# A change to a kernel

A Trainium2 kernel in Tile. Each change is traced through the code before it is run; then its result is given, and at the end why.

## The inputs

From the reference program:

~~~python
D_MODEL = 1024
BATCH = 1
SEQ = 256
DEPTH = 2
CTX_LEN = 256
GRID_W = 64
EPS = 1e-6
HALF = 0.5
D_FF = 2816
N_ADA = 9
CONV_CH = 384
CONV_K = 31
N_HEADS = 8
Q_LORA = 384
KV_LORA = 256
QK_NOPE = 64
QK_ROPE = 32
V_DIM = 64
ROPE_AXIS = QK_ROPE // 2
ROPE_BASE = 10000.0
ATTN_SCALE = (QK_NOPE + QK_ROPE) ** -0.5
Q_BLOCK = 128
FOURIER_GROUPS = 4
FOURIER_GROUP_CH = 128
FOURIER_WIDTH = FOURIER_GROUPS * FOURIER_GROUP_CH
MIX_WIDTH = 2 * CONV_CH + Q_LORA + KV_LORA + QK_ROPE + FOURIER_WIDTH
N_BRANCH = 3
kernel_name = 'hybrid_conv_mla_fourier_dit_block'
~~~

The reference program's inputs, by name, type and shape:

~~~text
x: float32 [1, 256, 1024]
c: float32 [1, 1024]
ctx: float32 [1, 256, 1024]
c_ctx: float32 [1024]
w_ada: float32 [2, 1024, 9216]
b_ada: float32 [2, 9216]
g_ffn1: float32 [2, 1024]
w1_ffn1: float32 [2, 1024, 2816]
w3_ffn1: float32 [2, 1024, 2816]
w2_ffn1: float32 [2, 2816, 1024]
g_mix: float32 [2, 1024]
w_in: float32 [2, 1024, 1952]
w_dw: float32 [2, 31, 384]
b_dw: float32 [2, 384]
ln_g_conv: float32 [2, 384]
ln_b_conv: float32 [2, 384]
w_pw_conv: float32 [2, 384, 1024]
b_pw_conv: float32 [2, 1024]
g_qnorm: float32 [2, 384]
w_uq: float32 [2, 384, 768]
g_kvnorm: float32 [2, 256]
w_ukv: float32 [2, 256, 1024]
w_o_mla: float32 [2, 512, 1024]
w_fourier: float32 [2, 512, 1024]
b_fourier: float32 [2, 1024]
w_bgate: float32 [2, 1024, 3072]
b_bgate: float32 [2, 3072]
w_out: float32 [2, 1024, 1024]
g_ffn2: float32 [2, 1024]
w1_ffn2: float32 [2, 1024, 2816]
w3_ffn2: float32 [2, 1024, 2816]
w2_ffn2: float32 [2, 2816, 1024]
g_final: float32 [1024]
~~~

## The kernel

This version passes the check below. Parts that the changes do not touch are left out, as marked.

~~~python
from contextlib import ExitStack
import numpy as np
import concourse.bass as bass
import concourse.tile as tile
from concourse import mybir
from concourse.masks import make_identity
F32 = mybir.dt.float32
F32R = mybir.dt.float32r
AF = mybir.ActivationFunctionType
ALU = mybir.AluOpType
PSUM = bass.MemoryType.PSUM
P = 128
D = 1024
KD = D // P
S = 256
T = 2 * S
DEPTH = 2
DFF = 2816
MF = DFF // P
MH = MF // 2
NH = 8
NOPE = 64
ROPE = 32
QKD = NOPE + ROPE
VD = 64
CONV_CH = 384
CONV_K = 31
Q_LORA = 384
KV_LORA = 256
FG = 4
FW = 512
EPS = 1e-6
SCALE = QKD ** -0.5
LAT, CTX = 0, 1
BLK = 8
_ROT = np.array([a * 16 + (1 - b) * 8 + c for a in range(2) for b in range(2) for c in range(8)])
_O_CONV, _O_CQ = 0, 2 * CONV_CH
_O_CKV = _O_CQ + Q_LORA
_O_KR = _O_CKV + KV_LORA
_O_F = _O_KR + ROPE
Z_ORDER = ["a0", "t0", "a1", "t1", "a2", "t2", "ckv0", "ckv1", "kr", "cq0", "cq1", "cq2"]
def _vec_layout():
    at, n = {}, 0
    for name, w in [
        ("g_ffn1", 8), ("g_mix", 8), ("g_ffn2", 8), ("b_ada", 72), ("b_dw", 3), ("w_dw", 93),
        ("ln_g", 3), ("ln_b", 3), ("b_pw", 8), ("g_q", 3), ("g_kv", 2), ("b_four", 8), ("b_bg", 24),
    ]:
        at[name] = (n, w)
        n += w
    return at, n
VEC, NVEC = _vec_layout()
def _blocks_of(w, cols=None):
    k, m = w.shape
    return w.reshape(k // P, P, m // P, P).transpose(2, 0, 1, 3)
def _pack_layer(i, l):
    seq = {}
    def put(name, blocks):
        b = np.asarray(blocks).reshape(-1, P, P)
        out = []
        for g in range(0, len(b), BLK):
            part = b[g : g + BLK]
            out.append(part.transpose(1, 0, 2).reshape(P, -1))
        seq[name] = out
    for f in ("ffn1", "ffn2"):
# ... lines 65 to 103 left out
def _pack_ada(i, l):
    w = i["w_ada"][l].reshape(D, 9, KD, P)
    return np.ascontiguousarray(w.transpose(1, 2, 3, 0)[2 if l == 0 else 0 :])
def _pack_ada_first(i):
    w = i["w_ada"][0].reshape(4, 2, P, 9, 4, 2, P)[:, :, :, :2]
    return np.ascontiguousarray(w.transpose(4, 0, 2, 1, 5, 3, 6)).reshape(4, 4, P, D)
def _cols(v):
    return v.reshape(-1, P).T
def _pack_vecs(i, l):
    out = np.zeros((P, NVEC), np.float32)
    def put(name, a):
        at, w = VEC[name]
        out[:, at : at + w] = a
    for k, n in [("g_ffn1", "g_ffn1"), ("g_mix", "g_mix"), ("g_ffn2", "g_ffn2"), ("b_ada", "b_ada"), ("b_dw", "b_dw"),
                 ("ln_g", "ln_g_conv"), ("ln_b", "ln_b_conv"), ("b_pw", "b_pw_conv"), ("g_q", "g_qnorm"),
                 ("g_kv", "g_kvnorm"), ("b_four", "b_fourier"), ("b_bg", "b_bgate")]:
        put(k, _cols(i[n][l]))
    w = i["w_dw"][l].reshape(CONV_K, 3, P).transpose(2, 1, 0).reshape(P, 93)
    put("w_dw", w)
    return out
def _constants():
# ... lines 125 to 133 left out
    col = np.tile(np.arange(64, dtype=np.float32), rows)
    inv = (1.0 / (np.float32(10000.0) ** (np.arange(8, dtype=np.float32) * np.float32(2.0) / np.float32(16.0)))).astype(np.float32)
    ar, ac = row[:, None] * inv, col[:, None] * inv
    a = np.concatenate([ar, ar, ac, ac], axis=1).astype(np.float32)
    sign = np.tile(np.repeat([-1.0, 1.0], 8), 2)
    rope = np.zeros((P, S), np.float32)
    rope[NOPE : NOPE + ROPE] = np.cos(a.astype(np.float64)).T
    rope[NOPE + ROPE :] = (np.sin(a.astype(np.float64)) * sign).T
    rope[:NOPE] = 1.0
    ctx = np.zeros((P, S), np.float32)
    ctx[:QKD] = 1.0
    return four, np.concatenate([rope, ctx], axis=1)
class Kern:
    def __init__(self, ctx, tc, nc, ap, offs):
        self.tc, self.nc, self.ap, self.offs = tc, nc, ap, offs
        pool = lambda name, bufs, **k: ctx.enter_context(tc.tile_pool(name=name, bufs=bufs, **k))
        self.cp = pool("const", 1)
        self.rawp = pool("raw", 3)
        self.whp = pool("wh", 5)
        self.wlp = pool("wl", 5)
        self.bp = pool("blk", 1)
        self.sp = pool("small", 3)
        self.pmm = pool("pmm", 8, space=PSUM)
        self.n = 0
        self.ahead = {}
        self.later = []
    BUFS = {"hid": 26, "kq": 4, "kt": 4, "tmp": 6, "cv": 3, "sq": 6, "ptmp": 2}
    def blk(self, tag, shape=(P, T), dt=F32, **k):
        self.n += 1
        return self.bp.tile(list(shape), dt, tag=tag, name=f"{tag}_{self.n}", bufs=self.BUFS[tag])
    def pair(self, dt=F32R):
        t = self.blk("kq", (P, 2, T), dt)
        return t[:, 0], t[:, 1]
    def small(self, shape, tag):
        self.n += 1
        return self.sp.tile(list(shape), F32, tag=tag, name=f"{tag}_{self.n}")
    def mm(self):
        self.n += 1
        return self.pmm.tile([P, T], F32, tag="mm", name=f"mm_{self.n}")
    def load(self, l, name, g):
        return self.ahead.pop((l, name, g), None) or self.fetch(l, name, g)
    def prefetch(self, *groups):
        for key in groups:
            self.ahead[key] = self.fetch(*key)
    def fetch(self, l, name, g):
        nc = self.nc
        off, ncol = self.offs[l][name][g]
        self.n += 1
        raw = self.rawp.tile([P, ncol], F32, tag="raw", name=f"raw_{self.n}", padded_shape=[P, 1024])
        src = self.ap[f"w{l}"][off : off + P * ncol].rearrange("(p n) -> p n", p=P)
        nc.sync.dma_start(out=raw, in_=src)
        return self.split_w(raw, ncol)
    def split_w(self, raw, ncol):
        nc = self.nc
        self.n += 1
        wh = self.whp.tile([P, ncol], F32R, tag="wh", name=f"wh_{self.n}", padded_shape=[P, 1024])
        wl = self.wlp.tile([P, ncol], F32R, tag="wl", name=f"wl_{self.n}", padded_shape=[P, 1024])
        a = nc.scalar.copy(out=wh, in_=raw)
        b = nc.vector.tensor_sub(out=wl, in0=raw, in1=wh.bitcast(F32))
        self.split = a.ins, b.ins
        return wh, wl
    def blocks(self, l, name, first=0):
        for g in range(first, len(self.offs[l][name])):
            ncol = self.offs[l][name][g][1]
            wh, wl = self.load(l, name, g)
            for b in range(ncol // P):
                yield wh[:, b * P : (b + 1) * P], wl[:, b * P : (b + 1) * P]
    def acc(self, *sums):
        nc = self.nc
        n = len(sums[0][1])
        for k in range(n):
            for out, terms in sums:
                (lh, ll), (rh, rl) = terms[k]
                nc.tensor.matmul(out, lh, rh, start=k == 0, stop=False)
                nc.tensor.matmul(out, lh, rl, start=False, stop=False)
                nc.tensor.matmul(out, ll, rh, start=False, stop=k == n - 1)
                self.pass_by(3 * rh.shape[-1])
    def after(self, cols, key, f):
        self.later.append([cols, key, f])
    def pass_by(self, cols):
        for e in list(self.later):
            e[0] -= cols
            if e[0] <= 0 and e in self.later:
                self.later.remove(e)
                e[2]()
    def need(self, key):
        while True:
            es = [e for e in self.later if e[1] == key]
            if not es:
                return
            for e in es:
                self.later.remove(e)
                e[2]()
    def split_from(self, src, hi, lo):
        self.nc.scalar.copy(out=hi, in_=src)
        self.nc.vector.tensor_sub(out=lo, in0=src, in1=hi.bitcast(F32))
    def add_square(self, acc, src):
        sq = self.blk("sq", (P, S))
        self.nc.scalar.activation(out=sq, in_=src, func=AF.Square)
        if acc is None:
            return sq
        self.nc.vector.tensor_add(out=acc, in0=acc, in1=sq)
        return acc
    def roots(self, accs, n, d):
        nc, nb = self.nc, n // P
        ps = self.mm()
        for tb in range(nb):
            for i, acc in enumerate(accs):
                nc.tensor.matmul(ps[:, tb : tb + 1], acc[:, tb * P : (tb + 1) * P], self.ones[:, 0:1], start=i == 0, stop=i == len(accs) - 1)
        with self.tc.high_priority():
            ms = self.small([P, 4], "ms")
            nc.vector.tensor_scalar(out=ms[:, :nb], in0=ps[:, :nb], scalar1=1.0 / d, scalar2=EPS, op0=ALU.mult, op1=ALU.add)
            r = self.small([P, 4], "r")
            nc.gpsimd.tensor_tensor(out=r[:, :nb], in0=ms[:, :nb], in1=self.mhalf[:, :nb], op=ALU.pow)
            diag = self.blk("sq", (P, S)) if n == S else self.blk("tmp")
            for tb in range(nb):
                nc.vector.tensor_scalar_mul(diag[:, tb * P : (tb + 1) * P], self.ident, r[:, tb : tb + 1])
        return ps, diag
    def spread(self, ps, diag, n):
        self.nc.tensor.matmul(ps[:, :n], self.ones, diag[:, :n], start=True, stop=True)
        return ps[:, :n]
    def rstd_of(self, accs, d):
        return self.spread(*self.roots(accs, S, d), S)
    def scale_only(self, kb, a, b):
        nc = self.nc
        h, hi, lo = self.h[kb][:, :S], self.uh[kb], self.ul[kb]
        bc = b[:, kb : kb + 1].to_broadcast([P, 2])
        nc.scalar.copy(out=hi[:, S : S + 2], in_=bc)
        nc.vector.tensor_sub(out=lo[:, S : S + 2], in0=bc, in1=hi[:, S : S + 2].bitcast(F32))
        nc.scalar.activation(out=hi[:, :S], in_=h, func=AF.Copy, scale=a[:, kb : kb + 1])
        nc.vector.scalar_tensor_tensor(out=lo[:, :S], in0=h, scalar=a[:, kb : kb + 1], in1=hi[:, :S].bitcast(F32), op0=ALU.mult, op1=ALU.subtract)
    SUMS, ROOTS = 4500, 6500
    def chain(self, key, accs, n, d, use, wait=1):
        def root():
            ps, diag = self.roots(accs, n, d)
            def rest():
                r = self.spread(ps, diag, n)
                with self.tc.high_priority():
                    use(r)
            self.after(wait * self.ROOTS, key, rest)
        self.after(wait * self.SUMS, key, root)
    def norm_mod(self, s, accs, a, b):
        def use(r):
            for kb in range(KD):
                self.modulate(s, kb, r, a, b)
        self.chain(("u", s), accs, S, D, use)
    def modulate(self, s, kb, r, a, b):
        nc = self.nc
        cs = slice(s * S, (s + 1) * S)
        y = self.blk("sq", (P, S))
        nc.vector.scalar_tensor_tensor(out=y, in0=self.h[kb][:, cs], scalar=a[:, kb : kb + 1], in1=r, op0=ALU.mult, op1=ALU.mult)
        hi, lo = self.uh[kb][:, cs], self.ul[kb][:, cs]
        if kb % 3 == 2:
            nc.scalar.activation(out=y, in_=y, func=AF.Identity, bias=b[:, kb : kb + 1])
            nc.scalar.copy(out=hi, in_=y)
            nc.gpsimd.tensor_sub(out=lo, in0=y, in1=hi.bitcast(F32))
        else:
            nc.scalar.activation(out=hi, in_=y, func=AF.Identity, bias=b[:, kb : kb + 1])
            nc.vector.scalar_tensor_tensor(out=lo, in0=y, scalar=b[:, kb : kb + 1], in1=hi.bitcast(F32), op0=ALU.add, op1=ALU.subtract)
    def u(self, kb, cols):
        return self.uh[kb][:, cols], self.ul[kb][:, cols]
    def ada_steps(self, todo):
        nc = self.nc
        cb = []
        for s in (LAT, CTX):
            t = self.blk("kt", (P, D))
            nc.sync.dma_start(out=t, in_=self.ap["crow"][s : s + 1, :].to_broadcast([P, D]))
            cb.append(t)
        for t in cb:
            nc.scalar.activation(out=t, in_=t, func=AF.Silu)
        junk = self.blk("kt", (P, D))
        for l, p in todo:
            m = self.mod[l % 2][p]
            streams = [LAT] if l == DEPTH - 1 and p > 4 else [LAT, CTX]
            for b in range(KD):
                raw = self.blk("kq", (P, D))
                nc.gpsimd.dma_start(out=raw, in_=self.ap[f"ada{l}"][p - (2 if l == 0 else 0), b])
                for s in streams:
                    nc.vector.scalar_tensor_tensor(
                        out=junk, in0=raw, scalar=1.0, in1=cb[s], op0=ALU.mult, op1=ALU.mult, accum_out=m[:, s, b : b + 1]
                    )
                if b < KD - 1:
                    yield
            bv = self.vec(l, "b_ada")[:, p * KD : (p + 1) * KD]
            for s in streams:
                nc.vector.tensor_add(out=m[:, s], in0=m[:, s], in1=bv)
                if p in (1, 4, 7):
                    g = self.vec(l, {1: "g_ffn1", 4: "g_mix", 7: "g_ffn2"}[p])
                    nc.vector.scalar_tensor_tensor(out=m[:, s], in0=m[:, s], scalar=1.0, in1=g, op0=ALU.add, op1=ALU.mult)
                if p in (2, 8):
                    nc.vector.tensor_scalar_mul(m[:, s], m[:, s], 0.5)
            yield
    def start_ada(self, todo):
        self.bg = self.ada_steps(todo)
        self.bg_rate = KD * len(todo) / (2 * MH + 2 * KD - 4)
        self.bg_due = 0.0
    def finish_ada(self):
        for _ in self.bg:
            pass
    def lead_in(self):
        nc = self.nc
        sums = self.blk("tmp")
        nc.scalar.activation(out=sums, in_=self.h[0], func=AF.Square)
        for kb in range(1, KD):
            sq = self.blk("tmp")
            nc.scalar.activation(out=sq, in_=self.h[kb], func=AF.Square)
            nc.vector.tensor_add(out=sums, in0=sums, in1=sq)
        shift, scale = self.mod[0][0], self.mod[0][1]
        bsh = self.vec(0, "b_ada")[:, :KD]
        bsc = self.cp.tile([P, KD], F32, name="bsc")
        nc.vector.tensor_scalar_add(bsc, self.vec(0, "b_ada")[:, KD : 2 * KD], 1.0)
        gain = self.vec(0, "g_ffn1")
        ps = [[self.mm(), self.mm()] for _ in range(2)]
        ws = []
        def product(m, ks):
            for j in range(2):
                wh, wl = ws[m][j]
                for k in ks:
                    c = slice(k * P, (k + 1) * P)
                    for i, (w, x) in enumerate(((wh, self.uh[k]), (wh, self.ul[k]), (wl, self.uh[k]))):
                        nc.tensor.matmul(ps[m][j], w[:, c], x, start=k == 0 and i == 0, stop=k == KD - 1 and i == 2)
        def sums_of(q):
            pa = self.mm()
            for part in range(4):
                raw = self.blk("kq", (P, D))
                nc.sync.dma_start(out=raw, in_=self.ap["ada_first"][q, part])
                for k2 in range(2):
                    kb = 2 * part + k2
                    for j in range(4):
                        c = k2 * 4 * P + j * P
                        nc.tensor.matmul(pa[32 * j : 32 * j + 32, :P], self.cs[:, kb, :], raw[:, c : c + P], start=kb == 0, stop=kb == KD - 1)
            return pa
        def vectors(q, pa):
            row = self.blk("sq", (P, S))
            nc.scalar.copy(out=row[:, :P], in_=pa[:, :P])
            nc.tensor.transpose(pa[:, P : 2 * P], row[:, :P], self.ident)
            for j in range(2):
                kb = 2 * q + j
                c = slice(kb, kb + 1)
                at = P + 64 * j
                nc.vector.tensor_scalar(out=scale[:, :, kb], in0=pa[:, at + 32 : at + 34], scalar1=bsc[:, c], scalar2=gain[:, c], op0=ALU.add, op1=ALU.mult)
                nc.vector.tensor_scalar(out=shift[:, :, kb], in0=pa[:, at : at + 2], scalar1=bsh[:, c], scalar2=None, op0=ALU.add)
            for j in range(2):
                for s in (LAT, CTX):
                    self.modulate(s, 2 * q + j, rs[s], scale[:, s], shift[:, s])
        def weights(m):
            ws.append([self.fetch(0, "ffn1_in", 2 * m + j) for j in range(2)])
        def vectors_after_weights(q, pa):
            a, b = self.split
            with self.tc.issue_after(a), self.tc.issue_after(b):
                vectors(q, pa)
        pa = sums_of(0)
        r = self.spread(*self.roots([sums], T, D), T)
        rs = [r[:, :S], r[:, S:]]
        weights(0)
        vectors_after_weights(0, pa)
        pa = sums_of(1)
        weights(1)
        vectors_after_weights(1, pa)
        product(0, (0, 1))
        product(1, (0, 1))
        vectors(2, sums_of(2))
        product(0, (2, 3))
        pa = sums_of(3)
        product(1, (2, 3))
        vectors(3, pa)
        for ks in ((4, 5), (6, 7)):
            product(0, ks)
            product(1, ks)
        return ps
    def vec(self, l, name):
        at, w = VEC[name]
        return self.vecs[l][:, at : at + w]
    def background(self, n=1):
        self.bg_due += n * self.bg_rate
        while self.bg_due >= 1:
            if self.mark is None:
                next(self.bg, None)
            else:
                with self.tc.issue_after(self.mark.ins):
                    next(self.bg, None)
            self.bg_due -= 1
    def resid(self, ps, kb, s, gate):
        cs = slice(s * S, (s + 1) * S)
        h = self.h[kb]
        self.mark = self.nc.vector.scalar_tensor_tensor(
            out=h[:, cs], in0=ps, scalar=gate[:, s, kb : kb + 1], in1=h[:, cs], op0=ALU.mult, op1=ALU.add
        )
    def out_proj(self, l, name, nk, rhs, streams, gate, norm=None, ahead=(), each=None):
        it = self.blocks(l, name)
        lasts = []
        tail = 0 if norm is None else ((3 if nk == KD else 2) if len(streams) == 2 else 1)
        acc = {s: [None] for s in streams}
        def after(m, s):
            if norm is not None:
                h = self.h[m][:, s * S : (s + 1) * S]
                if m < KD - 1:
                    acc[s][0] = self.add_square(acc[s][0], h)
                elif each is not None or s == CTX:
                    acc[s].append(self.add_square(None, h))
                else:
                    sq = self.blk("sq", (P, S))
                    self.nc.gpsimd.tensor_mul(out=sq, in0=h, in1=h)
                    acc[s].append(sq)
            if each is not None:
                each(m)
        for m in range(KD):
            w = [next(it) for _ in range(nk)]
            if m >= KD - tail:
                lasts.append((m, w))
                continue
            cols = slice(0, S * len(streams))
            ps = self.mm()
            self.acc((ps[:, cols], [(w[k], (rhs[k][0][:, cols], rhs[k][1][:, cols])) for k in range(nk)]))
            for s in streams:
# ... lines 449 to 454 left out
        for s in streams:
            cols = slice(s * S, (s + 1) * S)
            for m, w in lasts:
                ps = self.mm()
                self.acc((ps[:, :S], [(w[k], (rhs[k][0][:, cols], rhs[k][1][:, cols])) for k in range(nk)]))
                with self.tc.high_priority():
# ... lines 461 to 464 left out
    def ffn(self, l, f, streams, norm, ahead, lead=None, r=None, each=None):
# ... lines 466 to 469 left out
        for half in range(2):
            g = []
            def part(w, hid, cols, side_by_side):
                n = cols.stop - cols.start
                p1, p3 = self.mm(), self.mm()
                if r is not None:
                    n, cols = n + 2, slice(cols.start, cols.stop + 2)
                pair = [(p[:, :n], [(w[k][j], self.u(k, cols)) for k in range(KD)]) for j, p in enumerate((p1, p3))]
                if side_by_side:
# ... lines 479 to 482 left out
                if r is not None:
                    self.need("r")
                (gate_of if r is None else gate_late)(p1, p3, hid, cols)
            def gate_late(p1, p3, hid, cols):
                t, t3, b = self.blk("tmp", (P, S)), self.blk("sq", (P, S)), self.small([P, 4], "ms")
                nc.vector.tensor_tensor(out=t, in0=p1[:, :S], in1=r, op=ALU.mult)
                for j, p in enumerate((p1, p3)):
                    nc.vector.tensor_copy(out=b[:, j : j + 1], in_=p[:, S : S + 1])
                nc.scalar.activation(out=t, in_=t, func=AF.Silu, bias=b[:, 0:1])
                nc.vector.tensor_tensor(out=t3, in0=p3[:, :S], in1=r, op=ALU.mult)
                nc.vector.scalar_tensor_tensor(out=t, in0=t3, scalar=b[:, 1:2], in1=t, op0=ALU.add, op1=ALU.mult)
                self.split_from(t, hid[0][:, :S], hid[1][:, :S])
            def gate_of(p1, p3, hid, cols):
                n = cols.stop - cols.start
                t = self.blk("tmp", (P, n))
                nc.scalar.activation(out=t, in_=p1[:, :n], func=AF.Silu)
                self.mark = nc.vector.tensor_tensor(out=t, in0=p3[:, :n], in1=t, op=ALU.mult)
                self.split_from(t, hid[0][:, cols], hid[1][:, cols])
            m = 0
            for p1, p3 in lead or ():
                g.append((self.blk("hid", dt=F32R), self.blk("hid", dt=F32R)))
                gate_of(p1, p3, g[m], slice(0, nt))
                m += 1
            lead = None
            while m < MH:
                n = 2 if len(streams) == 2 and half == 0 and m == 0 else 1
                ws = []
                for _ in range(n):
                    w1 = [next(it) for _ in range(KD)]
                    w3 = [next(it) for _ in range(KD)]
                    ws.append(list(zip(w1, w3)))
                    g.append((self.blk("hid", dt=F32R), self.blk("hid", dt=F32R)))
                for i, cols in enumerate([slice(s * S, (s + 1) * S) for s in streams] if n == 2 else [slice(0, nt)]):
                    for s in streams[i : i + 1] if n == 2 else streams:
                        self.need(("u", s))
                    for j in range(n):
                        part(ws[j], g[m + j], cols, m == 0 and j == 0 and half == 0)
                m += n
                self.background(n)
            self.out_proj(l, f"{f}_out{half}", MH, g, streams, gate, norm if half else None, ahead if half else (), each if half else None)
    def zproj(self, l, name, cols):
        w = list(self.blocks(l, "z_" + name))
        ps = self.mm()
        n = cols.stop - cols.start
        self.acc((ps[:, :n], [(w[k], self.u(k, cols)) for k in range(KD)]))
        return ps[:, :n]
    def conv_steps(self, l, v, acc, ns):
# ... lines 530 to 532 left out
        mid = CONV_K // 2
        grid = lambda t: t[:, : ns * S].rearrange("p (s t) -> p s t", s=ns)
        order = [mid] + [k for k in range(CONV_K) if k != mid]
        def tap(j, k, helper):
# ... lines 537 to 542 left out
            elif helper:
                tmp = grid(self.blk("ptmp"))[:, :, lo:hi]
                nc.gpsimd.tensor_scalar(out=tmp, in0=src, scalar1=c, scalar2=self.zero, op0=ALU.mult, op1=ALU.add)
                nc.gpsimd.tensor_add(out=dst, in0=dst, in1=tmp)
            else:
                nc.vector.scalar_tensor_tensor(out=dst, in0=src, scalar=c, in1=dst, op0=ALU.mult, op1=ALU.add)
        def steps(blocks, helper):
            for k in order:
                for j in blocks:
                    tap(j, k, helper)
                    yield
        return steps((0, 1), False), steps((2,), True)
    def conv_norm(self, l, acc, ns, out):
        nc, n = self.nc, ns * S
        cols = slice(0, n)
        out += [(self.blk("hid", dt=F32R), self.blk("hid", dt=F32R)) for _ in range(3)]
        lg, lb = self.vec(l, "ln_g"), self.vec(l, "ln_b")
        tot = self.blk("tmp")
        nc.vector.tensor_add(out=tot[:, cols], in0=acc[0][:, cols], in1=acc[1][:, cols])
        nc.vector.tensor_add(out=tot[:, cols], in0=tot[:, cols], in1=acc[2][:, cols])
        def use(r):
            for j in range(3):
                y = acc[j][:, cols]
                nc.vector.tensor_tensor(out=y, in0=y, in1=r, op=ALU.mult)
                nc.scalar.activation(out=y, in_=y, func=AF.Silu, scale=lg[:, j : j + 1], bias=lb[:, j : j + 1])
                self.split_from(y, out[j][0][:, cols], out[j][1][:, cols])
        def centre():
            ps = self.mm()
            nc.tensor.matmul(ps[:, cols], self.ones, tot[:, cols], start=True, stop=True)
            with self.tc.high_priority():
                sums = self.blk("tmp")
                for j in range(3):
                    nc.vector.scalar_tensor_tensor(
                        out=acc[j][:, cols], in0=ps[:, cols], scalar=-1.0 / CONV_CH, in1=acc[j][:, cols], op0=ALU.mult, op1=ALU.add
                    )
                    if j == 0:
                        nc.scalar.activation(out=sums[:, cols], in_=acc[j][:, cols], func=AF.Square)
                        continue
                    sq = self.blk("tmp")
                    nc.scalar.activation(out=sq[:, cols], in_=acc[j][:, cols], func=AF.Square)
                    nc.vector.tensor_add(out=sums[:, cols], in0=sums[:, cols], in1=sq[:, cols])
            self.chain("conv", [sums], n, CONV_CH, use, wait=1.5)
        self.after(self.SUMS, "conv", centre)
    def lora_norm(self, l, z, gname, n, key):
        nc = self.nc
        out = [(self.blk("hid", dt=F32R), self.blk("hid", dt=F32R)) for _ in z]
        def use(r):
            for j, b in enumerate(z):
                g = self.vec(l, gname)[:, j : j + 1]
                nc.vector.scalar_tensor_tensor(out=b[:, :n], in0=b[:, :n], scalar=g, in1=r, op0=ALU.mult, op1=ALU.mult)
                self.split_from(b[:, :n], out[j][0][:, :n], out[j][1][:, :n])
        with self.tc.high_priority():
            acc = self.blk("tmp")
            nc.scalar.activation(out=acc[:, :n], in_=z[0][:, :n], func=AF.Square)
            for b in z[1:]:
                sq = self.blk("tmp")
                nc.scalar.activation(out=sq[:, :n], in_=b[:, :n], func=AF.Square)
                nc.vector.tensor_add(out=acc[:, :n], in0=acc[:, :n], in1=sq[:, :n])
        self.chain(key, [acc], n, len(z) * P, use, wait=1.8)
        return out
    def rope_keys(self, src):
        nc = self.nc
        lo, hi = slice(NOPE, QKD), slice(QKD, P)
        f = self.blk("tmp")
        nc.scalar.copy(out=f[lo, S:], in_=src[lo, S:])
        t = self.blk("sq", (P, S))
        nc.vector.tensor_tensor(out=f[lo, :S], in0=src[lo, :S], in1=self.rope[lo, :S], op=ALU.mult)
        nc.vector.tensor_tensor(out=t[lo, :], in0=src[hi, :S], in1=self.rope[hi, :S], op=ALU.mult)
        nc.vector.tensor_add(out=f[lo, :S], in0=f[lo, :S], in1=t[lo, :])
        kt = []
        for _ in range(4):
            t = self.blk("kt", (P, 2, T), F32R)
            kt.append((t[:, 0], t[:, 1]))
        kr = kt[0]
        for rows in (lo, hi):
            nc.scalar.copy(out=kr[0][rows], in_=f[lo])
            nc.vector.tensor_sub(out=kr[1][rows], in0=f[lo], in1=kr[0][lo].bitcast(F32))
        for to in kt[1:]:
            for dst, src in zip(to, kr):
                nc.gpsimd.tensor_scalar(
                    out=dst[NOPE:], in0=src[NOPE:].bitcast(F32), scalar1=self.one[NOPE:], scalar2=self.zero[NOPE:], op0=ALU.mult, op1=ALU.add
                )
        return kt
    def scores(self, u):
        nc, nk = self.nc, u["nkb"] * P
        (qh, ql), (kh, kl) = u["q"], u["k"]
        ps = self.mm()
        qc = slice(u["s"] * S + u["qb"] * P, u["s"] * S + (u["qb"] + 1) * P)
        kc = slice(u["key0"], u["key0"] + nk)
        self.acc((ps[:, :nk], [((qh[:, qc], ql[:, qc]), (kh[:, kc], kl[:, kc]))]))
        nb = self.small([P, 1], "nb")
        self.top = nc.vector.reduce_max(out=nb, in_=ps[:, :nk], axis=mybir.AxisListType.X, negate=True)
        p = self.blk("tmp" if nk > S else "sq", (P, nk))
        sm = self.small([P, 1], "sm")
        self.exp = nc.scalar.activation(out=p, in_=ps[:, :nk], func=AF.Exp, bias=nb, accum_out=sm)
# ... lines 638 to 641 left out
    def turn(self, u):
        nkb, qb, p = u["nkb"], u["qb"], u["p"]
        if qb == 0:
            self.n += 1
            pool, tag = (self.whp, "wh") if u["hh"] == 0 else (self.wlp, "wl")
            u["pt"].append(pool.tile([P, 4 * S], F32, tag=tag, name=f"pt{tag}_{self.n}").rearrange("p (k q) -> p k q", q=S))
        pp = self.mm()
        for kb in range(nkb):
            self.nc.tensor.transpose(pp[:, kb * P : (kb + 1) * P], p[:, kb * P : (kb + 1) * P], self.ident)
        src = pp[:, : nkb * P].rearrange("p (k q) -> p k q", q=P)
        self.nc.scalar.copy(out=u["pt"][0][:, :nkb, qb * P : (qb + 1) * P], in_=src)
    def values(self, pair, vals):
        po = self.mm()
        u = pair[0]
        b0, nk = u["key0"] // P, u["nkb"]
        for kb in range(nk):
            for h in pair:
                rows = slice(h["hh"] * VD, (h["hh"] + 1) * VD)
                c = slice(h["pr"] * P + rows.start, h["pr"] * P + rows.stop)
                self.nc.tensor.matmul(po[rows, :S], vals[b0 + kb][:, c], h["pt"][0][:, kb], start=kb == 0, stop=kb == nk - 1)
            self.pass_by(4 * S)
        cs = slice(u["s"] * S, (u["s"] + 1) * S)
        self.split_from(po[:, :S], u["o"][0][:, cs], u["o"][1][:, cs])
    def attention(self, l, last, streams, cols, kvn, cqn, kt, vals, first, fill, ahead, each):
        nc = self.nc
        att, units, done = [], [], {}
        ks, qs, wbs = {}, {}, {}
        def load_pair(pr):
            wbs[pr] = list(self.blocks(l, f"qk{pr}"))
        def keys(pr):
            wb = wbs[pr]
            pk = self.mm()
            self.acc((pk, [(wb[6 + k], kvn[k]) for k in range(2)]))
            for hh in range(2):
                kh, kl = kt[(2 * pr + hh) % 4]
                self.split_from(pk[hh * NOPE : (hh + 1) * NOPE], kh[:NOPE], kl[:NOPE])
                ks[2 * pr + hh] = (kh, kl)
            att.append((self.blk("hid", dt=F32R), self.blk("hid", dt=F32R)))
        def queries(pr, hh):
            wb = wbs[pr]
            pq = self.mm()
            self.acc((pq[:, cols], [(wb[hh * 3 + k], (cqn[k][0][:, cols], cqn[k][1][:, cols])) for k in range(3)]))
            qf = self.blk("tmp")
            nc.vector.tensor_tensor(out=qf[:, cols], in0=pq[:, cols], in1=self.rope[:, cols], op=ALU.mult)
            qh, ql = self.pair()
            self.split_from(qf[:, cols], qh[:, cols], ql[:, cols])
            qs[2 * pr + hh] = (qh, ql)
        for pr in range(NH // 2):
            for hh in range(2):
                for s in streams:
                    pt = []
                    for qb in range(2):
                        units.append({"pr": pr, "hh": hh, "s": s, "qb": qb, "nkb": 4 if s == LAT else 2, "key0": 0 if s == LAT else S, "pt": pt})
        per = len(units) // NH
        load_pair(0)
# ... lines 697 to 701 left out
        for i in range(len(units) + lag + 1):
            if i < len(units):
                u = units[i]
                h = 2 * u["pr"] + u["hh"]
                u["q"], u["k"], u["o"] = qs[h], ks[h], att[u["pr"]]
                self.scores(u)
                each(i)
                at = i % per
                if at == 0 and u["hh"] == 0 and u["pr"] + 1 < NH // 2:
                    load_pair(u["pr"] + 1)
                if u["pr"] + 1 == NH // 2 and u["hh"] == 0 and at == 0:
                    self.prefetch(ahead)
                if at == max(0, per - 4) and u["hh"] == 1 and u["pr"] + 1 < NH // 2:
                    keys(u["pr"] + 1)
                if at == max(0, per - 3) and 0 < h + 1 < NH and h + 1 not in qs:
                    queries((h + 1) // 2, (h + 1) % 2)
            if i >= len(units) and fill:
                fill.pop(0)()
            if 0 <= i - lag < len(units):
                self.turn(units[i - lag])
            j = i - lag - 1
            if 0 <= j < len(units) and units[j]["qb"] == 1:
                u = units[j]
                key = u["pr"], u["s"]
                done.setdefault(key, []).append(u)
                if len(done[key]) == 2:
                    self.values(done[key], vals)
# ... lines 729 to 731 left out
    def mixer(self, l, last, norm, each=None):
        nc = self.nc
        streams = [LAT] if last else [LAT, CTX]
        ns = len(streams)
        cols = slice(0, ns * S)
        full = slice(0, T)
        ckv = list(self.pair(F32))
        cq = list(self.pair(F32)) + [self.blk("tmp")]
        heads = [("ckv0", ckv[0], [LAT, CTX]), ("ckv1", ckv[1], [LAT, CTX]), ("cq0", cq[0], streams)]
        ws = [list(self.blocks(l, "z_" + name)) for name, _, _ in heads]
        for s in (LAT, CTX):
            self.need(("u", s))
            cl = slice(s * S, (s + 1) * S)
            for part in (slice(0, 2), slice(2, 3)):
                todo = [(dst, w) for (_, dst, of), w in zip(heads[part], ws[part]) if s in of]
                if not todo:
                    continue
                ps = [self.mm() for _ in todo]
                self.acc(*[(q[:, :S], [(w[k], self.u(k, cl)) for k in range(KD)]) for q, (_, w) in zip(ps, todo)])
                for q, (dst, _) in zip(ps, todo):
                    nc.scalar.copy(out=dst[:, cl], in_=q[:, :S])
        kvn = self.lora_norm(l, ckv, "g_kv", T, "kv")
        for j in (1, 2):
            ps = self.zproj(l, f"cq{j}", cols)
            nc.scalar.copy(out=cq[j][:, cols], in_=ps)
        cqn = self.lora_norm(l, cq, "g_q", ns * S, "q")
        kt = self.rope_keys(self.zproj(l, "kr", full))
        v = [self.blk("cv") for _ in range(3)]
        for j in range(3):
            pa, pt = self.zproj(l, f"a{j}", cols), self.zproj(l, f"t{j}", cols)
            sg = self.blk("tmp", (P, ns * S))
            gate = nc.scalar.activation(out=sg, in_=pt, func=AF.Sigmoid)
            nc.vector.tensor_tensor(out=v[j][:, cols], in0=pa, in1=sg, op=ALU.mult)
        self.need("kv")
        self.need("q")
        vals = []
        warm = self.small([P, 1], "warm")
        with self.tc.issue_after(gate.ins):
            nc.scalar.activation(out=warm, in_=self.zero, func=AF.Exp)
        def value_rows():
            vw = self.load(l, "v", 0)
            for tb in range(4):
                tc_ = slice(tb * P, (tb + 1) * P)
                ps = self.mm()
                self.acc((ps, [((kvn[k][0][:, tc_], kvn[k][1][:, tc_]), (vw[0][:, k * T : (k + 1) * T], vw[1][:, k * T : (k + 1) * T])) for k in range(2)]))
                vals.append(self.blk("hid"))
                nc.scalar.copy(out=vals[-1], in_=ps)
        nt = 2 * ns
        zt, zs = [], []
        def project(i):
            wh, wl = self.load(l, "z_f", i)
            if i == 0:
                zt.extend(self.mm() for _ in range(nt))
            for tb in range(nt):
                tc_ = slice(tb * P, (tb + 1) * P)
                for j in range(2):
                    k = 2 * i + j
                    c = slice(j * T, (j + 1) * T)
                    for n, (x, w) in enumerate(((self.uh, wh), (self.uh, wl), (self.ul, wh))):
                        nc.tensor.matmul(zt[tb], x[k][:, tc_], w[:, c], start=k == 0 and n == 0, stop=k == KD - 1 and n == 2)
                self.pass_by(6 * T)
                if i == KD // 2 - 1:
                    zs.append((self.blk("hid", dt=F32R), self.blk("hid", dt=F32R)))
                    self.split_from(zt[tb], *zs[tb])
        conv = [self.blk("hid") for _ in range(3)]
        near, far = self.conv_steps(l, v, conv, ns)
        def taps(n, ins):
            with self.tc.issue_after(ins):
                for _ in range(n):
                    next(near, None)
        per_m, at_m = (4, 4) if last else (5, 3)
        def during(i):
            taps(1 if last else i % 4 // 3, self.top.ins)
            if last or i % 2:
                with self.tc.issue_after(self.soft.ins):
                    next(far, None)
        att = self.attention(l, last, streams, cols, kvn, cqn, kt, vals, value_rows, [lambda: project(0), lambda: project(1)], (l, "z_f", 0), during)
        with self.tc.issue_after(self.soft.ins):
            for _ in far:
                pass
        fw = self.const_split(0, 2 * S + 2 * P)
        four = []
        part = lambda c0, n: (fw[0][:, c0 : c0 + n], fw[1][:, c0 : c0 + n])
        batches = [[(g, s) for g in (2 * i, 2 * i + 1) for s in streams] for i in range(2)] if ns == 2 else [[(g, LAT) for g in range(FG)]]
        ev, od = slice(0, P), slice(P, S)
        def over_tokens(batch):
            bh, bl = self.blk("kq", (P, 4, S), F32R), self.blk("kq", (P, 4, S), F32R)
            for i in range(2):
                ps = self.mm()
                for j in range(2):
                    g, s = batch[2 * i + j]
                    gc = slice(g * P, (g + 1) * P)
                    self.acc((ps[:, j * S : (j + 1) * S], [((zs[2 * s + tb][0][:, gc], zs[2 * s + tb][1][:, gc]), part(tb * S, S)) for tb in range(2)]))
                src = ps.rearrange("p (g t) -> p g t", g=2)
                self.split_from(src, bh[:, 2 * i : 2 * i + 2], bl[:, 2 * i : 2 * i + 2])
            return bh, bl
        def over_channels(bh, bl):
            ps = self.mm()
            self.acc((ps.rearrange("p (g t) -> p g t", g=4), [(part(2 * S + P, P), (bh[:, :, od], bl[:, :, od]))]))
            odd = self.blk("tmp", (P, 4, P))
            nc.scalar.copy(out=odd, in_=ps.rearrange("p (g t) -> p g t", g=4))
            for i in range(2):
                two = slice(2 * i, 2 * i + 2)
                ps = self.mm().rearrange("p (h g t) -> p h g t", h=2, g=2)
                even = ps[:, 0]
                self.acc((even, [(part(2 * S, P), (bh[:, two, ev], bl[:, two, ev]))]))
                self.acc((ps[:, 1, :, :2], [(part(2 * S, P), (bh[:, two, P : P + 2], bl[:, two, P : P + 2]))]))
                f = self.blk("tmp", (P, 2, S))
                nc.scalar.copy(out=f[:, :, 0:S:P], in_=ps.rearrange("p h g t -> p g h t")[:, :, :, 0])
                nc.vector.tensor_sub(out=f[:, :, 1:P], in0=even[:, :, 1:], in1=odd[:, two, 1:])
                nc.vector.tensor_add(out=f[:, :, S - 1 : P : -1], in0=even[:, :, 1:], in1=odd[:, two, 1:])
                fh, fl = self.blk("hid", dt=F32R), self.blk("hid", dt=F32R)
                self.split_from(f.rearrange("p g t -> p (g t)"), fh, fl)
                if ns == 2:
                    four.append((fh, fl))
                else:
                    four.extend((fh[:, j * S : (j + 1) * S], fl[:, j * S : (j + 1) * S]) for j in range(2))
        warm = self.small([P, 1], "warm")
        with self.tc.issue_after(self.exp.ins):
            nc.scalar.activation(out=warm, in_=self.zero, func=AF.Sigmoid)
        project(2)
        project(3)
        spectra = [over_tokens(b) for b in batches]
        for x in spectra:
            over_channels(*x)
        macc = [self.blk("hid") for _ in range(KD)]
        bb = self.vec(l, "b_bg")
        def branch(name, gi, src, bias, final=None, step=None):
            it, ig = self.blocks(l, name), self.blocks(l, f"bg{gi}")
            for m in range(KD):
                pg = self.mm()
                self.acc((pg[:, cols], [(next(ig), self.u(k, cols)) for k in range(KD)]))
                gt = self.blk("tmp", (P, ns * S))
                nc.scalar.activation(out=gt, in_=pg[:, cols], func=AF.Sigmoid, bias=bb[:, gi * KD + m : gi * KD + m + 1])
                py = self.mm()
                self.acc((py[:, cols], [(next(it), (x[0][:, cols], x[1][:, cols])) for x in src]))
                dst = macc[m][:, cols] if gi == 2 else gt
# ... lines 869 to 876 left out
                if step is not None:
                    step(m, mark.ins)
        y = []
        def normalise(m, ins):
            if m < at_m:
                taps(per_m, ins)
            elif m == at_m:
                taps(100, ins)
                self.conv_norm(l, conv, ns, y)
        branch("wf", 2, four, self.vec(l, "b_four"), step=lambda m, ins: taps(per_m, ins))
        branch("wo", 1, att, None, step=normalise)
        self.need("conv")
        mg = []
        def fin(m):
            mh, ml = self.pair() if m < 4 else (self.blk("hid", dt=F32R), self.blk("hid", dt=F32R))
            self.split_from(macc[m][:, cols], mh[:, cols], ml[:, cols])
            mg.append((mh, ml))
        branch("pw", 0, y, self.vec(l, "b_pw"), final=fin)
        self.out_proj(l, "out", KD, mg, streams, self.mod[l % 2][5], norm, ((l, "ffn2_in", 0), (l, "ffn2_in", 1)), each)
    def const_split(self, c0, n):
        self.n += 1
        raw = self.rawp.tile([P, n], F32, tag="raw", name=f"raw_{self.n}", padded_shape=[P, 1024])
        self.nc.sync.dma_start(out=raw, in_=self.ap["four"][:, c0 : c0 + n])
        wh, wl = self.split_w(raw, n)
        return wh, wl
    def run(self):
        nc, cp, ap = self.nc, self.cp, self.ap
        csrc = cp.tile([P, KD, 2], F32, name="csrc")
        nc.sync.dma_start(out=csrc, in_=ap["cc"])
        self.h = []
        for kb in range(KD):
            hb = self.bp.tile([P, T], F32, tag=f"h{kb}", name=f"h{kb}", bufs=1)
            nc.sync.dma_start(out=hb, in_=ap["xt"][kb])
            self.h.append(hb)
        self.vecs = [cp.tile([P, NVEC], F32, name=f"vec{l}") for l in range(DEPTH)]
        self.rope = cp.tile([P, T], F32, name="rope")
        gfin = cp.tile([P, KD], F32, name="gfin")
        def tables(l):
            nc.sync.dma_start(out=self.vecs[l], in_=ap[f"vec{l}"])
            at, w = VEC["g_q"]
            nc.vector.tensor_scalar_mul(self.vecs[l][:, at : at + w], self.vecs[l][:, at : at + w], SCALE)
        tables(0)
        self.ident = cp.tile([P, P], F32, name="ident")
        make_identity(nc, self.ident)
        self.ones = cp.tile([P, P], F32, name="ones")
        nc.vector.memset(self.ones, 1.0)
        self.zero = cp.tile([P, 1], F32, name="zero")
        nc.vector.memset(self.zero, 0.0)
        self.one = cp.tile([P, 1], F32, name="one")
        nc.vector.memset(self.one, 1.0)
        self.mhalf = cp.tile([P, 4], F32, name="mhalf")
        nc.vector.memset(self.mhalf, -0.5)
        self.cs = cp.tile([P, KD, 32], F32, name="cs")
        nc.vector.memset(self.cs, 0.0)
        nc.scalar.activation(out=self.cs[:, :, 0:2], in_=csrc, func=AF.Silu)
        self.mod = [[cp.tile([P, 2, KD], F32, name=f"mod{j}_{p}") for p in range(9)] for j in range(2)]
        self.uh = [self.bp.tile([P, T], F32R, tag=f"uh{k}", name=f"uh{k}", bufs=1) for k in range(KD)]
        self.ul = [self.bp.tile([P, T], F32R, tag=f"ul{k}", name=f"ul{k}", bufs=1) for k in range(KD)]
# ... lines 935 to 938 left out
        def norm(l, k):
            a, b = self.mod[l % 2][k + 1], self.mod[l % 2][k]
            return lambda s, acc: self.norm_mod(s, acc, a[:, s], b[:, s])
# ... lines 942 to 956 left out
            def late(s, acc):
                self.chain("r", acc, S, D, lambda q: nc.scalar.copy(out=r, in_=q))
            self.mixer(l, last, late, lambda m: self.scale_only(m, a, b))
            def weigh(m):
                nc.scalar.activation(out=self.h[m][:, S:T], in_=self.h[m][:, :S], func=AF.Copy, scale=gfin[:, m : m + 1])
# ... lines 962 to 970 left out
    arrays, offs = {}, []
# ... lines 972 to 992 left out
def kernel(**inputs):
# ... lines 994 to 996 left out
    arrays, offs = _host_arrays(i)
    nc = bacc.Bacc("TRN2", target_bir_lowering=False, num_devices=1, dynamic_dma_scratch_size=4096)
    ap = {}
    for name, a in arrays.items():
        ap[name] = nc.dram_tensor(f"in_{name}", a.shape, mybir.dt.from_np(a.dtype), kind="ExternalInput").ap()
    ap["out"] = nc.dram_tensor("out_t", (KD, P, S), F32, kind="ExternalOutput").ap()
# ... lines 1003 to 1008 left out
~~~

## The check

Each version is built for the chip and then run in the instruction-level simulator with its race detector on. The run must end, and the outputs must be finite and agree with the reference within bounds. A version can fail by a data race, a semaphore race, a deadlock, NaN or inf, wrong values, a read of memory that it has not written, or a refusal by the build. The simulator fills memory that was never written with NaN and refuses most reads of bytes that still belong to an earlier tile. Tile gives a tile its slot at its first write; tiles of one tag take their slots in the order in which the code first writes them, while other ready work may be reordered; a deadlock over slots is found when the kernel is built.

## Change 1, to the kernel above

~~~diff
--- before.py
+++ after.py
@@ -343,7 +343,7 @@
         bsc = self.cp.tile([P, KD], F32, name="bsc")
         nc.vector.tensor_scalar_add(bsc, self.vec(0, "b_ada")[:, KD : 2 * KD], 1.0)
         gain = self.vec(0, "g_ffn1")
-        ps = [[self.mm(), self.mm()] for _ in range(2)]
+        ps = [[self.mm(), self.mm()] for _ in range(3)]
         ws = []
         def product(m, ks):
             for j in range(2):
@@ -355,7 +355,7 @@
         def sums_of(q):
             pa = self.mm()
             for part in range(4):
-                raw = self.blk("kq", (P, D))
+                raw = self.blk(("kq", "kt")[part % 2], (P, D))
                 nc.sync.dma_start(out=raw, in_=self.ap["ada_first"][q, part])
                 for k2 in range(2):
                     kb = 2 * part + k2
@@ -384,7 +384,9 @@
                 vectors(q, pa)
         pa = sums_of(0)
         r = self.spread(*self.roots([sums], T, D), T)
-        rs = [r[:, :S], r[:, S:]]
+        sums = self.blk("tmp")
+        nc.scalar.copy(out=sums, in_=r)
+        rs = [sums[:, :S], sums[:, S:]]
         weights(0)
         vectors_after_weights(0, pa)
         pa = sums_of(1)
@@ -392,14 +394,18 @@
         vectors_after_weights(1, pa)
         product(0, (0, 1))
         product(1, (0, 1))
-        vectors(2, sums_of(2))
+        pa = sums_of(2)
         product(0, (2, 3))
+        weights(2)
+        vectors_after_weights(2, pa)
+        product(1, (2, 3))
         pa = sums_of(3)
-        product(1, (2, 3))
+        product(2, (0, 1))
         vectors(3, pa)
+        product(2, (2, 3))
         for ks in ((4, 5), (6, 7)):
-            product(0, ks)
-            product(1, ks)
+            for m in range(3):
+                product(m, ks)
         return ps
     def vec(self, l, name):
         at, w = VEC[name]
~~~

### Trace

1. Hunks in the diff's order.
 - `ps` in `lead_in` goes from 2 to 3 pairs of `mm` tiles, so 6 PSUM accumulators of one bank each.
 - `sums_of`: `raw` alternates between tags `kq` and `kt`, shape (P, D), 4 slots each.
 - `r` is copied by ScalarE into a new `tmp` tile under the name `sums`; `rs` now slices that SBUF tile.
 - The tail: `weights(2)` and `vectors_after_weights(2, pa)` are added, plus four `product(2, ...)` stages; `product(1, (2, 3))` and `sums_of(3)` move.
 - The last loop runs over m = 0, 1, 2. Tags touched: `raw`, `wh`, `wl`, `mm`, `kq`, `kt`, `sq`, `tmp`.

2. PSUM slots. `pmm` has 8 slots, and a slot is taken at first write. `sums_of(0)` takes one, and `roots`/`spread` takes a second. The second is released after `nc.scalar.copy(out=sums, in_=r)`. `pa` for q = 0 and q = 1 is released after the `nc.vector.tensor_scalar` reads in `vectors`. `product(0, (0, 1))` and `product(1, (0, 1))` write 4 accumulators. `pa` of q = 2 makes 5. After `vectors(2)`, `pa` of q = 3 and the third pair make 4 + 1 + 2 = 7. Seven of 8, so the third pair fits in PSUM.

3. Accumulation flags. Could the moved stages disturb an open group? Each `ps[m][j]` has its own bank, `start=k == 0 and i == 0` happens once per tile at k = 0, and `stop` at k = 7. For m = 2 the stages are (0,1), (2,3), (4,5), (6,7), so all eight k occur, in order. Sums are complete.

4. Tag `kt` in `sums_of`. A slot must hold (P, D) float32 = 4096 bytes; `rope_keys` uses (P, 2, T) float32r, also 4096 bytes. Parts 1 and 3 of four calls make 8 `kt` tiles over 4 slots, each released by its 8 matmuls. `ada_steps` is a generator, so its `kt` tiles are first written only when it is advanced. Whether some unseen line of `run` advances it earlier is not visible. At most 3 slots (two `cb` and `junk`) would be held, leaving one to rotate. No finding.

5. The copy of `r`. Does rebinding `sums` harm `roots([sums], T, D)`? That call is evaluated before the rebinding, and no inner function names `sums`. The new tile is written in full, [P, T], before `rs` is sliced. In `modulate`, `in1=r` becomes an SBUF operand beside `self.h[kb]`, legal for VectorE. Tag `tmp` has 6 slots; the new tile keeps one until `vectors(3)`, and the old squares are released by their adds. This is sound.

6. Weight slots. `fetch` ends in `split_w`, which makes one `wh` and one `wl` tile: `self.whp = pool("wh", 5)`, `self.wlp = pool("wl", 5)`, with no `bufs` override at the tile call. `weights(m)` does two fetches:
 - `weights(0)`: wh #1, #2.
 - `weights(1)`: wh #3, #4.
 - `weights(2)`: wh #5, #6.
 The same count holds for wl. Does any of #1 to #5 die before #6 is written? `product(m, ks)` reads `w[:, c]` with c = k*128, so #1 and #2 are read until `product(0, (6, 7))`, #3 and #4 until `product(1, (6, 7))`, #5 until `product(2, (6, 7))`. None is released by an earlier stage. Tile #6 therefore has to wait for a stage with k = 7, most quickly `product(0, (6, 7))`.

7. Is that wait merely late, since Tile may put other ready TensorE work ahead of `product(2, ...)`? `product(0, (4, 5))` and `(6, 7)` do not read ws[2], so reordering on TensorE could in principle let them go first. What they need is `self.uh[4]` to `self.uh[7]` and the matching `ul`.

8. Who writes `uh[4]` and `uh[5]`? `vectors(2, pa)` does, by `self.modulate(s, 2 * q + j, ...)` with 2*q + j = 4, 5. It is now called through `vectors_after_weights(2, pa)`: `a, b = self.split`, then `with self.tc.issue_after(a), self.tc.issue_after(b):`. `self.split = a.ins, b.ins` was last set by the second fetch of `weights(2)`, so `a` is the ScalarE copy that writes wh #6 and `b` is the VectorE subtraction that writes wl #6. Every ScalarE instruction traced in `vectors(2)` is placed behind `a`, and every VectorE one behind `b`. That includes `nc.scalar.copy(out=row[:, :P], in_=pa[:, :P])`, the first instruction of `vectors`, and the ScalarE activations that write `hi` in `modulate`.

9. The chain then closes on itself:
 - `a` (first write of wh #6) waits for a `wh` slot.
 - The slot waits for the last reader of one of #1 to #5, a `product(m, (6, 7))`.
 - `product(0, (6, 7))` adds into the same `ps[0][j]` as `product(0, (4, 5))`, and follows it.
 - `product(0, (4, 5))` reads `uh[4]` and `uh[5]`, written by `vectors(2)`.
 - `vectors(2)` is held behind `a`.
 For m = 1 or m = 2 the path is the same, because every m needs k = 4 and 5. No reordering opens it, since each link is a data dependency, a slot release or the explicit edge.

10. Did the earlier calls have the same shape? `vectors_after_weights(0, pa)` waits on #2 and `vectors_after_weights(1, pa)` on #4, both within 5 slots, so those splits need no release. In the old code `vectors(2, sums_of(2))` had no edge and only four tiles were held. The sixth tile is what is new.

11. Correction to a possible escape: could fewer `wh` slots be held because a group is narrower? `product` slices up to column 1024 of each tile, and `padded_shape=[P, 1024]` fixes the slot. One slot per tile stands. Unseen lines that prefetch into `wh` could only occupy more.

12. `raw` has 3 slots, each released after its `a` and `b`. The sixth fetch can land its DMA, but its split cannot start.

13. The rest. `ffn` consumes `lead` by `for p1, p3 in lead or ()`, so a third pair is taken and m starts at 3. The first group passed to `self.blocks` lies in left-out lines of `ffn`, so whether it follows the length of `lead` cannot be told. It would matter only if the build got through. One fewer `background` call falls in the `while m < MH` loop of half 0, with 8 left in that loop; the length of `todo` is also unseen.

14. Weighing. PSUM, the `kt` rotation and the copy of `r` hold. The sixth `wh`/`wl` tile against 5 slots, tied to `vectors(2)` by `issue_after`, is a cycle on every schedule, and a slot deadlock is found when the kernel is built, before any value could be compared. The forecast is a deadlock.

Verdict before the run: it deadlocks (chance of passing: 3 in 100).

### Result

The version deadlocked.

~~~text
DeadlockException: Deadlock detected!
Tile wh_56_437 (needed by I-439, InstTensorCopy from kernel.py::191) is waiting for a slot of tag 'wh' of pool 'wh' (bufs=5); all of that tag's slots are held by wh_26_241, wh_28_247, wh_40_317, wh_42_323, wh_54_431.
Tile kq_124_962 (needed by I-963, InstDMACopy from kernel.py::310) is waiting for a slot of tag 'kq' of pool 'blk' (bufs=4); all of that tag's slots are held by kq_103_812, kq_113_885, kq_114_889, kq_93_739.
Tile raw_94_743 (needed by I-744, InstDMACopy from kernel.py::184) is waiting for a slot of tag 'raw' of pool 'raw' (bufs=3); all of that tag's slots are held by raw_55_435, raw_81_663, raw_83_669.
If the tiles on a line above must be live at the same time, raise bufs= for their tag or give some of them another tag.
  line 1009, in kernel: with tile.TileContext(nc) as tc, ExitStack() as ctx:
~~~

## Trying a fix

Step 9 found this cycle. `wh_56_437` is its sixth `wh` tile; the five holders are #1 to #5, and I-439 is `a`. The `raw` and `kq` lines are downstream waits. The repair removes the `issue_after` link that holds `vectors(2)`.

~~~diff
--- before.py
+++ after.py
@@ -398,5 +398,5 @@
         product(0, (2, 3))
         weights(2)
-        vectors_after_weights(2, pa)
+        vectors(2, pa)
         product(1, (2, 3))
         pa = sums_of(3)
~~~

`vectors(2)` and `vectors(3)` then need nothing from the sixth pair, so `product(0, (6, 7))` can run and release #1. Slots stay at five and PSUM at seven banks; `pa` of q = 3 is first written before `ps[2]`. This relies on Tile passing the waiting split. The larger risk is the left-out first group in `ffn`: if fixed at 4 instead of following `lead`, values come out wrong. Chance of passing: 77 in 100.

The patched version passed the check.

The run confirms that the build finishes and the values agree with three pairs in flight; the patched version was not run on a chip. The patch cures the fault by giving up only the order of `vectors(2)` behind the new splits. "PSUM at seven banks" holds once `pa` of q = 2 is released; before that eight can be live, which still fits. The risk in `ffn` was a guess at left-out lines. Calling `vectors_after_weights(2, pa)` before `weights(2)` would likely also serve; untested.

## Why change 1 failed

The rule is that a slot comes free only after its tile's last use, so when all of a tag's slots are held, work which the last use of every holder needs may not be ordered behind the write that waits for a slot. The check's text says that a slot is taken at the first write, the message names the five holders and the waiting tile, and the edge is in the code. Before the change `lead_in` held four tiles of each weight tag, and `vectors(2)` carried no edge to a split.

On a chip. The build stops while the instructions are being ordered, so no program exists and nothing reaches a chip.

The trace in hindsight. Steps 6, 8 and 9 decided it, and they hold. The message does not print the `issue_after` edge; the code gives it, and the pass after that edge alone was removed bears it out. Step 11's remark on prefetches and step 13's on `self.blocks` rest on left-out lines. The deadlock did not settle step 13, but the patched version, which returns three pairs from `lead_in` and leaves `ffn` unchanged, gave right values in the simulator. The doubts on PSUM, the `kt` rotation and the copied `r` are likewise settled for the simulator only, by the patched version, which leaves those lines as the change wrote them.

To carry over. When one more group of weights is kept live across staged products, count the live tiles of its tag against `bufs`, and check whether any ordering, such as an `issue_after` edge, puts the work that must release a slot behind the first write of the tile that waits for it.
